# A change to a kernel

A Trainium2 kernel in raw Bass. Each change is traced through the code before it is run; then its result is given, and at the end why.

## The inputs

From the reference program:

~~~python
D_MODEL = 1024
BATCH = 1
SEQ = 512
DEPTH = 1
GRID_W = 64
CTX_LEN = 256
EPS = 1e-6
NA_HEADS = 8
HEAD_DIM = 64
NA_WIDTH = NA_HEADS * HEAD_DIM
NA_ROWS = 8
NA_COLS = 16
ROPE_THETA = 10000.0
SSD_HEADS = 8
SSD_HEAD_DIM = 64
SSD_WIDTH = SSD_HEADS * SSD_HEAD_DIM
SSD_GROUPS = 2
SSD_STATE = 128
SSD_CONV = 3
SSD_CHUNK = 128
GN = SSD_GROUPS * SSD_STATE
XBC_WIDTH = SSD_WIDTH + 2 * GN
MIX_WIDTH = NA_WIDTH + SSD_WIDTH
IN_WIDTH = 3 * NA_WIDTH + SSD_WIDTH + XBC_WIDTH + 2 * SSD_HEADS
D_FF = 2816
FFN_CONV = 3
DEPTH_2 = 2
N_META = 16
ATT_BLOCK = 128
ATT_HEADS = 16
ATT_HEAD_DIM = 64
DN_HEADS = 8
DN_HEAD_DIM = 128
DN_CONV = 4
DN_CHUNK = 64
FFN_DIM = 2816
N_ATTN_LAYERS = (DEPTH_2 + 1) // 2
N_DN_LAYERS = DEPTH_2 // 2
ATT_HD = ATT_HEADS * ATT_HEAD_DIM
DN_HD = DN_HEADS * DN_HEAD_DIM
ATT_IN = 4 * ATT_HD + ATT_HEADS
DN_IN = 4 * DN_HD + 2 * DN_HEADS
NEG = -1e30
_drawn_inputs = setup_inputs
def setup_inputs(seed=0):
    out = dict(first_inputs(seed))
    for name, value in second_inputs(seed + 1).items():
        if name != "x":
            out[name + "_2"] = value
    return out
def setup_inputs(seed=0):
    import zlib
    import numpy as np
    out = dict(_drawn_inputs(seed))
    spreads = {}
    factors = {'rpb': 3.511, 'ssd_conv_b': 7.49, 'ssd_d': 4.266, 'ffn_conv_b': 8.0}
    for name, (base, spread) in spreads.items():
        noise = np.random.default_rng([zlib.crc32(name.encode()), seed]).standard_normal(out[name].shape)
        drawn = base * np.exp(spread * noise) if base else spread * noise
        out[name] = __import__('jax').numpy.asarray(drawn.astype(out[name].dtype))
    for name, factor in factors.items():
        out[name] = (out[name] * factor).astype(out[name].dtype)
    return out
~~~

## The kernel

This version passes the check below. Parts that the changes do not touch are left out, as marked.

~~~python
from collections import deque, namedtuple
from contextlib import ExitStack
import numpy as np
import concourse.bass as bass
from concourse import mybir
F = mybir.dt.float32
R = mybir.dt.float32r
ALU = mybir.AluOpType
ACT = mybir.ActivationFunctionType
AX = mybir.AxisListType
D = 1024
KD = D // 128
S = 512
# ... lines 14 to 23 left out
NRAW = 3
# ... lines 25 to 52 left out
class Signals:
# ... lines 54 to 58 left out
    def mark(self, sem, *event):
        self.count[sem] += 1
        self.value[(sem, *event)] = self.count[sem]
    def at(self, sem, *event):
        return self.value[(sem, *event)]
    def up(self, sem, *event):
        self.sent[sem] += 1
        assert self.value[(sem, *event)] >= self.sent[sem], (sem, event)
        return self.handles[sem]
# ... lines 68 to 70 left out
    def up(self):
        self.n += 1
        return self.sem
# ... lines 74 to 76 left out
    def wait_ge(self, sem, value):
        if self.met.get(sem.name, 0) < value:
            self.eng.wait_ge(sem, value)
            self.met[sem.name] = value
Panel = namedtuple("Panel", "stage m kc spans w k0 c0 group")
# ... lines 82 to 88 stand in the diff
SIGNALS = {}
def program(nc, io):
    ctx = ExitStack()
    with ctx:
        handles = {n: ctx.enter_context(nc.semaphore(n)) for n in SEMS}
        sig = Signals(handles)
        at, up = sig.at, sig.up
# ... lines 96 to 98 left out
        def sbt(stack, name, shape, dt=F):
            return stack.enter_context(nc.sbuf_tensor("t_" + name, shape, dt))
        ps = [ctx.enter_context(nc.psum_tensor(f"ps{i}", [128, 512], F)) for i in range(8)]
        MUL, ADD, SUB = ALU.mult, ALU.add, ALU.subtract
# ... lines 103 to 110 left out
        def put(kind, *ix, banks=0, of=4):
            plan.append((kind, *ix))
            if banks:
                banks_at[(kind, *ix)] = [next_bank(rings[of]) for _ in range(banks)]
            for name in SIGNALS.get(kind, "").split():
                sem, _, tag = name.partition("/")
                sig.mark(sem, kind, *ix, *([tag] if tag else []))
        def bank(*item):
            return banks_at[item]
# ... lines 120 to 124 left out
        small = sbt(ctx, "small", [128, 48])
# ... lines 126 to 130 left out
        raw = [sbt(ctx, f"raw{i}", [128, KD, 128]) for i in range(NRAW)]
# ... lines 132 to 137 left out
        def col(name, i=0, n=1):
            a = COL[name][0] + i
            return vec[:, a:a + n]
# ... lines 141 to 216 left out
        state = {"load": 0, "raw": 0, "cut": 0}
# ... lines 218 to 237 left out
        def flush(before=1 << 30, now=1 << 30):
# ... lines 239 to 360 left out
        def root_of(n, src, ready, scale, dst, hold=(), sums=True):
# ... lines 362 to 381 left out
        def norm_tensor(pe, w, held, free):
# ... lines 383 to 393 left out
            def spread(u):
# ... lines 395 to 398 left out
                for b, some in zip(bank("spread", u), parts_of(n)):
                    held(b)
                    a0 = some[0][1][0]
# ... lines 402 to 413 left out
        def norm_scalar(ac, w):
# ... lines 415 to 427 left out
            def roots_(u):
# ... lines 429 to 439 left out
                if rest:
                    ins = ac.activation(x[0:rest, full:full + 1], src[0:rest, full:full + 1], ACT.Sqrt, scale=scale,
                                        bias=eps[0:rest, 0:1])
                ins.then_inc(up("rooted", "roots", u), 1)
            def spread(u):
                n, _, _, _, dst, hold, _ = norms[u]
# ... lines 446 to 463 left out
        def norm_vector(dv, w):
# ... lines 465 to 472 left out
            def spread(u):
                n, _, _, _, dst, hold, _ = norms[u]
# ... lines 475 to 480 left out
                a0, wide = some[0][1][0], some[-1][1][0] + some[-1][1][1] - some[0][1][0]
                dv.tensor_copy(dst[:, a0:a0 + wide], ps[b][:, 0:wide]).then_inc(up("rstd_d", "spread", u), 1)
# ... lines 483 to 485 left out
        def sync_load(sp, w):
            def load(r):
                kind, i = stream[r]
                if r >= NRAW:
                    was, k = stream[r - NRAW]
# ... lines 491 to 553 left out
        NW = S + CT + 1
        s1 = ExitStack()
        zs = sbt(s1, "zs", [128, 4, S])
        xbc = sbt(s1, "xbc", [128, 8, NW])
        dts = sbt(s1, "dts", [128, 6, 16])
# ... lines 559 to 668 left out
        def front_scalar(ac, w):
            def turn_x(i):
                _, n, dst, t0 = comes[i]
# ... lines 672 to 692 left out
            def norm1(c):
                for x, a in (("x", (0, S, 0)), ("c", (S, S + CT, 1))):
                    i, _ = sqb_at["norm1", c, x]
                    w.wait_ge(s.normed, at("normed", "norm1", c, x))
                    ac.activation(hh[:, c, a[0]:a[1]], sqb[i][:, 0:a[1] - a[0]], ACT.Identity,
                                  bias=mod[:, c, a[2]:a[2] + 1], scale=1.0).then_inc(up("hi_set", "norm1", c, x), 1)
# ... lines 699 to 760 left out
        bias = sbt(sc, "nab", [128, 4, 256])
# ... lines 762 to 907 left out
        def softplus_low(dv, w, st, x, a, *of):
            dv.tensor_scalar(a, x, -1.0, None, MUL).then_inc(st.up(), 1)
            w.wait_ge(st.sem, st.n)
            dv.tensor_tensor(a, a, x, ALU.min).then_inc(up("sp_in", *of, "0"), 1)
        def softplus_one(dv, w, a, b, exped, *of):
            w.wait_ge(s.sp_out, at("sp_out", *exped, "0"))
            dv.tensor_scalar(a, b, 1.0, None, ADD).then_inc(up("sp_in", *of, "1"), 1)
        def softplus_end(dv, w, st, out, x, a, b, c, logged, *of):
            w.wait_ge(s.sp_out, at("sp_out", *logged, "1"))
# ... lines 917 to 930 left out
            dv.tensor_tensor(out, a, c, ADD).then_inc(up("sp_done", *of), 1)
        def first_scalar(ac, w):
            def take_qk(j):
# ... lines 934 to 936 left out
                if i >= 2:
                    w.wait_ge(s.roped, at("roped", "rope", i - 2, "3"))
# ... lines 939 to 961 left out
            def take_z(j):
                m, spans = panels[j].m, evac(j)
                w.wait_ge(s.mm_done, at("mm_done", j))
                ac.activation(zs[:, m, :], spans[0][0], ACT.Copy).then_inc(up("took_a", "take", j), 1)
            def silu_x(g):
                y = xbc[:, 4 * g:4 * g + 4, :]
                w.wait_ge(s.conved, at("conved", "conv", 4 * g + 3))
                ac.activation(y, y, ACT.Silu).then_inc(up("act_fn", "silu_x", g), 1)
            def silu_z():
                w.wait_ge(s.took_a, at("took_a", "take", end_of("z") - 1))
                ac.activation(zs[:, :, :], zs[:, :, :], ACT.Silu).then_inc(up("act_fn", "silu_z"), 1)
# ... lines 973 to 977 left out
            def turn_v(i):
                b, = bank("turn_v", i)
                w.wait_ge(s.turned, at("turned", "turn_v", i))
                w.wait_ge(s.sp_done, at("sp_done", "softplus", 0))
                ac.activation(V[:, i, :], ps[b][:, :], ACT.Copy).then_inc(up("copied", "turn_v", i), 1)
            def na_scores(i):
                x = sco[i % NSC]
                w.wait_ge(s.maxed, at("maxed", "na_scores", i))
                ac.activation(x[:, :], x[:, :], ACT.Exp, bias=mx[:, i:i + 1],
                              accum_out=rs[:, i:i + 1]).then_inc(up("exped", "na_scores", i), 1)
            def na_turn(i):
                b, = bank("na_turn", i)
                w.wait_ge(s.turned, at("turned", "na_turn", i))
                if i >= 2:
                    w.wait_ge(s.weighed, at("weighed", "na_values", i - 2))
# ... lines 993 to 996 left out
        def first_vector(dv, w, st):
            recip_at = {}
            def rope(i):
                b, = bank("rope", i)
                p = rope_j(i)
                dst = qT[:, i, :] if i < 4 else kT[:, i - 4, 0:S]
                w.wait_ge(s.multiplied, at("multiplied", "rope", i))
                w.wait_ge(s.sin_in, 16)
                w.wait_ge(s.cos_in, 16)
                if i >= 2:
                    w.wait_ge(s.roped, at("roped", "rope", i - 2, "3"))
                dv.tensor_tensor(rt[i % 2], ps[b][:, :], sinr, MUL).then_inc(up("roped", "rope", i, "1"), 1)
                dv.tensor_tensor(qs[i % 2], qs[i % 2], cosr, MUL).then_inc(up("roped", "rope", i, "2"), 1)
                w.wait_ge(s.roped, at("roped", "rope", i, "2"))
                dv.tensor_tensor(permuted(dst), natural(qs[i % 2]), natural(rt[i % 2]),
                                 ADD).then_inc(up("roped", "rope", i, "3"), 1)
# ... lines 1013 to 1031 left out
            def conv(m):
                u, y = pad[m % 2], xbc[:, m, :]
                w.wait_ge(s.took_a, at("took_a", "take", xbc_j + m))
                dv.tensor_scalar(y, u[:, 0:NW], col("conv_w0", m), col("conv_b", m), MUL, ADD).then_inc(st.up(), 1)
# ... lines 1036 to 1041 left out
            def na_scores(i):
# ... lines 1043 to 1045 left out
                w.wait_ge(s.scored, at("scored", "na_scores", i))
# ... lines 1047 to 1055 left out
            def na_turn(i):
                w.wait_ge(s.exped, at("exped", "na_scores", i))
                dv.reciprocal(rs[:, i:i + 1], rs[:, i:i + 1]).then_inc(st.up(), 1)
                recip_at[i] = st.n
            def na_values(i):
                h, j = divmod(i, 4)
                b, = bank("na_values", i)
                w.wait_ge(s.weighed, at("weighed", "na_values", i))
# ... lines 1064 to 1068 left out
        def first_gpsimd(po, w, st):
            def na_scores(i):
                h, j = divmod(i, 4)
                x0 = 8 * (KS[j] - 16 * j + 16)
                w.wait_ge(s.rel_in, 16 * (h + 1))
# ... lines 1074 to 1076 left out
                po.tensor_tensor(bias[:, j, :], rel[:, x0:x0 + 256], mask[:, j, :],
# ... lines 1078 to 1082 left out
        mh = sbt(sa, "mh", [128, KD, S], R)
        ml = sbt(sa, "ml", [128, KD, S], R)
        sb_ = ExitStack()
        xtm = rows_of(kT).rearrange("p (c n) -> p c n", n=512)
        Btm = sbt(sb_, "Btm", [128, 6, 256])
        Hst = sbt(sb_, "Hst", [128, 2, 4, 512])
        Hrun = vflat[:, 2048:3072].rearrange("p (d n) -> p d n", d=2)
# ... lines 1090 to 1106 stand in the diff
        STATES = [(d, ORDERS[d][n], n == 0) for n in range(5) for d in range(2)]
        sa = ExitStack()
        fhh = sbt(sa, "fhh", [128, KD, S], R)
        fhl = sbt(sa, "fhl", [128, KD, S], R)
        fh = sbt(sa, "fh", [128, 8, S], R)
        fl = sbt(sa, "fl", [128, 8, S], R)
        gp = [sbt(sa, f"gp{i}", [128, S + 2]) for i in range(2)]
        gy = [sbt(sa, f"gy{i}", [128, S]) for i in range(2)]
        sa.close()
# ... lines 1116 to 1156 stand in the diff
            put_square(SQ_SSD, m)
        put_busy(NORM_SSD, 0, 9)
        put_roots(NORM_SSD)
        put_busy(NORM_SSD, 1, 1)
        put_spread(NORM_SSD)
        put_busy(NORM_SSD, 2, 2)
        for m in range(4):
            put("mixs", m)
            sig.mark("lo_pool" if m % 2 else "lo_dve", "mixs", m)
        def mixs_low(m):
            return ("lo_pool" if m % 2 else "lo_dve", "mixs", m)
# ... lines 1168 to 1202 left out
        def heads(x):
            return x.rearrange("p (h d) -> p h d", d=64)
        def over(x, n):
            return x.unsqueeze(2).broadcast_to([128, x.shape[1], n])
        def four(a):
            return a.rearrange("p (e n) -> p e n", e=4)
        def scan_tensor(pe, w, held, free):
            def mix(j):
                b, = bank("mix", j)
# ... lines 1212 to 1214 left out
                    ins = pe.transpose(ps[b][:, 128 * m:128 * m + 128], otm[:, j, 128 * m:128 * m + 128], C("ident"))
                ins.then_inc(up("turned", "mix", j), 1)
                free[b] = [(s.lo_dve, at("lo_dve", "mix", j))]
            def rates1():
                b, b2 = bank("rates1")
# ... lines 1220 to 1232 stand in the diff
                held(b)
                w.wait_ge(s.act_fn, at("act_fn", "silu_x", 1))
                for m in range(4):
                    ins = pe.transpose(ps[b][:, 128 * m:128 * m + 128], xbc[:, m, TOK[c]:TOK[c] + 128], C("ident"))
                ins.then_inc(up("turned", "turn_s", c, "0"), 1)
                held(b2)
                for m in range(2):
                    ins = pe.transpose(ps[b2][:, 128 * m:128 * m + 128], xbc[:, 4 + m, TOK[c]:TOK[c] + 128],
                                       C("ident"))
                ins.then_inc(up("turned", "turn_s", c, "1"), 1)
                free[b] = [(s.copied, at("copied", "turn_s", c, "0"))]
                free[b2] = [(s.copied, at("copied", "turn_s", c, "1"))]
            def state_(k):
                d, c, _ = STATES[k]
                b, = bank("state", k)
                held(b)
                name = "pool_x" if d else "scaled"
                w.wait_ge(handles[name], at(name, "state", k))
# ... lines 1251 to 1257 stand in the diff
                c, g = divmod(u, 2)
                b, *bs = bank("prep", u)
                held(b)
                w.wait_ge(s.act_fn, at("act_fn", "silu_x", 1))
                pe.matmul(ps[b][:, 0:128], xbc[:, 4 + g, TOK[c]:TOK[c] + 128], xbc[:, 6 + g, TOK[c]:TOK[c] + 128],
                          start=True, stop=True).then_inc(up("multiplied", "prep", u, "cb"), 1)
                free[b] = [(s.scaled, at("scaled", "prep", u, "cb"))]
                for d, b in enumerate(bs):
                    held(b)
                    for e in range(4):
                        hd = 8 * d + 4 * g + e
                        ins = pe.matmul(ps[b][:, 128 * e:128 * e + 128], dA[:, c, hd:hd + 1].to_broadcast([128, 128]),
                                        C(TRI[d]), start=True, stop=True)
                    ins.then_inc(up("multiplied", "prep", u, str(d)), 1)
                    free[b] = [(s.exped, at("exped", "prep", u, f"c{d}"))]
            def yout(u):
                c, g = divmod(u, 2)
                b, = bank("yout", u)
                held(b)
# ... lines 1277 to 1283 stand in the diff
                    for d in range(2):
                        x = 2 * (u % 2) + d
                        pe.matmul(o, x1[c % 2][:, d, 64 * hd:64 * hd + 64], Ms[x][:, 128 * e:128 * e + 128],
                                  start=d == 0, stop=False)
                        ins = pe.matmul(o, Hst[:, d, c, 64 * hd:64 * hd + 64], Cs[x][:, 128 * e:128 * e + 128],
                                        start=False, stop=d == 1)
                ins.then_inc(up("weighed", "yout", u), 1)
                free[b] = [(s.scaled, at("scaled", "yout", u, "a1"))]
            return {"mix": mix, "rates1": rates1, "turn_s": turn_s, "state": state_, "prep": prep, "yout": yout}
        def scan_scalar(ac, w):
            def mix(j):
                b, = bank("mix", j)
                w.wait_ge(s.turned, at("turned", "mix", j))
                for m in range(4):
                    src = ps[b][:, 128 * m:128 * m + 128].rearrange("p (w r) -> p r w", r=8)
# ... lines 1299 to 1307 stand in the diff
                ac.activation(wend[:, :, :], wend[:, :, :], ACT.Exp).then_inc(up("exped", "rates1", "we"), 1)
            def turn_s(c):
                b, b2 = bank("turn_s", c)
                w.wait_ge(s.turned, at("turned", "turn_s", c, "0"))
# ... lines 1312 to 1327 stand in the diff
            def mixs(m):
                w.wait_ge(s.normed, at("normed", "mixs", m))
                ac.activation(mh[:, 4 + m, :], zs[:, m, :], ACT.Copy).then_inc(up("hi_set", "mixs", m), 1)
            def norm2(c):
                i, _ = sqb_at["norm2", c]
                w.wait_ge(s.normed, at("normed", "norm2", c))
                ac.activation(fhh[:, c, :], sqb[i][:, 0:S], ACT.Identity, bias=mod[:, SH2 + c, 0:1],
                              scale=1.0).then_inc(up("hi_set", "norm2", c), 1)
            def take_up1(j):
# ... lines 1337 to 1341 left out
                w.wait_ge(s.pool_x, at("pool_x", "gp_zero"))
# ... lines 1343 to 1345 left out
            def fconv(f):
                w.wait_ge(s.conved, at("conved", "fconv", f))
                ac.activation(gy[f % 2][:, :], gy[f % 2][:, :], ACT.Silu).then_inc(up("act_fn", "fconv", f), 1)
            def glu(f):
                g = next(i for i, (g0, gn) in enumerate(GROUPS) if f < g0 + gn)
                j = first_of("up1", g) + 2 * (f - GROUPS[g][0]) + 1
                w.wait_ge(s.took_d, at("took_d", "take", j))
# ... lines 1353 to 1359 stand in the diff
                b, = bank("mix", j)
                w.wait_ge(s.hi_set, at("hi_set", "mix", j))
                for m in range(4):
                    src = ps[b][:, 128 * m:128 * m + 128].rearrange("p (w r) -> p r w", r=8)
                    hv = mh[:, m, 0:S].rearrange("p (r w) -> p r w", w=64)[:, :, 16 * j:16 * j + 16]
# ... lines 1365 to 1381 stand in the diff
            def state_(k):
                d, c, _ = STATES[k]
                if d:
# ... lines 1385 to 1393 stand in the diff
                b, = bank("state", k)
                if first:
# ... lines 1396 to 1410 stand in the diff
                w.wait_ge(s.multiplied, at("multiplied", "prep", u, "cb"))
                if u >= 2:
                    w.wait_ge(s.scaled, at("scaled", "prep", u - 2, "m1"))
                for d in range(2):
                    ins = dv.tensor_tensor(CBm[u % 2][:, d, :], ps[b][:, 0:128], C(TRI[d]), MUL)
# ... lines 1416 to 1436 stand in the diff
                                     MUL).then_inc(up("scaled", "prep", u, f"m{d}"), 1)
            def yout(u):
                c, g = divmod(u, 2)
# ... lines 1440 to 1458 stand in the diff
                if m % 2 == 0:
                    w.wait_ge(s.hi_set, at("hi_set", "mixs", m))
                    w.wait_ge(s.normed, at("normed", "mixs", m))
                    dv.tensor_tensor(ml[:, 4 + m, :], zs[:, m, :], mh[:, 4 + m, :].bitcast(F),
                                     SUB).then_inc(up("lo_dve", "mixs", m), 1)
            def take_gated(j):
# ... lines 1465 to 1468 left out
                if p.stage == "down1":
                    was = wo_j + p.m if p.group == 0 else first_of("down1", p.group - 1) + p.m
                    w.wait_ge(s.took_d, at("took_d", "take", was))
# ... lines 1472 to 1474 left out
            def gain2():
                w.wait_ge(s.mod_set, at("mod_set", "modset", 23))
                dv.scalar_tensor_tensor(out=gain1[:, 2, :], in0=mod[:, SC2:SC2 + 8, 0], scalar=1.0,
                                        in1=col("norm2_w", 0, 8), op0=ADD, op1=MUL).then_inc(up("scaled", "gain2"), 1)
            def norm2(c):
                i, last = sqb_at["norm2", c]
                w.wait_ge(s.rstd_a, at("rstd_a", "spread", NORM_1))
# ... lines 1482 to 1488 left out
                dv.scalar_tensor_tensor(out=fhl[:, c, :], in0=sqb[i][:, 0:S], scalar=mod[:, SH2 + c, 0:1],
                                        in1=fhh[:, c, :].bitcast(F), op0=ADD,
                                        op1=SUB).then_inc(up("lo_dve", "norm2", c), 1)
            def fconv(f):
# ... lines 1493 to 1499 left out
                dv.tensor_scalar(y, u[:, 0:S], col("fconv_w0", f), col("fconv_b", f), MUL, ADD).then_inc(st.up(), 1)
# ... lines 1501 to 1506 left out
            def take_up1(j):
# ... lines 1508 to 1512 left out
                w.wait_ge(s.act_fn, at("act_fn", "fconv", f))
                dv.tensor_tensor(gy[f % 2][:, :], gy[f % 2][:, :], evac(j)[0][0],
                                 MUL).then_inc(up("took_d", "take", j), 1)
            def glu(f):
                g = next(i for i, (g0, gn) in enumerate(GROUPS) if f < g0 + gn)
                k = f - GROUPS[g][0]
                w.wait_ge(s.hi_set, at("hi_set", "glu", f))
# ... lines 1520 to 1526 stand in the diff
            def x1_(c):
                i = c % 2
                w.wait_ge(s.copied, at("copied", "turn_s", c, "0"))
                if c >= 2:
                    w.wait_ge(s.weighed, at("weighed", "yout", 2 * (c - 2) + 1))
                for d in range(2):
                    ins = po.tensor_tensor(heads(x1[i][:, d, :]), heads(xtm[:, c, :]),
                                           over(dts[:, c, 8 * d:8 * d + 8], 64), MUL)
                ins.then_inc(up("pool_x", "x1", c), 1)
            def state_(k):
                d, c, _ = STATES[k]
                if not d:
# ... lines 1539 to 1547 stand in the diff
                for d in range(2):
                    x = 2 * (u % 2) + d
                    w.wait_ge(s.exped, at("exped", "prep", u, f"c{d}"))
                    po.tensor_tensor(four(Cs[x][:, :]), four(Cs[x][:, :]),
                                     xbc[:, 6 + g, TOK[c]:TOK[c] + 128].unsqueeze(1).broadcast_to([128, 4, 128]),
                                     MUL).then_inc(up("pool_x", "prep", u, f"c{d}"), 1)
            def mixs(m):
                if m % 2:
                    w.wait_ge(s.hi_set, at("hi_set", "mixs", m))
                    po.tensor_tensor(ml[:, 4 + m, :], zs[:, m, :], mh[:, 4 + m, :].bitcast(F),
                                     SUB).then_inc(up("lo_pool", "mixs", m), 1)
            def gp_zero():
                w.wait_ge(s.scaled, at("scaled", "gain2"))
                po.memset(gp[0][:, :], 0.0)
                po.memset(gp[1][:, :], 0.0).then_inc(up("pool_x", "gp_zero"), 1)
# ... lines 1563 to 1566 left out
        s1 = ExitStack()
# ... lines 1568 to 1573 left out
        sb_ = ExitStack()
# ... lines 1575 to 1604 left out
        s1 = ExitStack()
# ... lines 1606 to 1609 left out
        sb_ = ExitStack()
# ... lines 1611 to 1731 left out
        KEYS = tiles_of(L)
        P_AT = [0, 528, 928, 1200, 1344]
# ... lines 1734 to 1968 left out
        for c0 in range(0, KD, 4):
# ... lines 1970 to 1993 left out
        def forget_tensor(pe, w, held, free):
# ... lines 1995 to 2033 left out
            def row_max(p, i):
                n, a, wide = ASPLIT[i]
                t0, tn = TILES[n]
                bs = bank("row_max", p, i)
# ... lines 2038 to 2057 left out
            def turn_max(p):
                bs = bank("turn_max", p)
                w.wait_ge(s.maxed, at("maxed", "row_max", p, 5))
                for b, some in zip(bs, (TILES[0:3], TILES[3:5])):
                    held(b)
                    for t0, tn in some:
                        a0 = some[0][0]
# ... lines 2065 to 2068 left out
            def weights(p, i):
                k, q0, wide = BSPLIT[i]
                t0, tn = KEYS[k]
                bs = bank("weights", p, i)
# ... lines 2073 to 2086 left out
            def mixing(p, half):
# ... lines 2088 to 2093 left out
                ks = [k for k, (t0, _) in enumerate(KEYS) if t0 < q0 + wide]
# ... lines 2095 to 2109 left out
        def roots_scalar(ac, w, u, src, w_, scale):
# ... lines 2111 to 2113 left out
            return ac.activation(x[0:rest, full:full + w_], src[0:rest, full:full + w_], ACT.Sqrt, scale=scale,
                                 bias=eps[0:rest, 0:1])
        def forget_scalar(ac, w):
# ... lines 2117 to 2173 left out
            def weights(p, i):
                k, q0, wide = BSPLIT[i]
                t0, tn = KEYS[k]
                c0 = P_AT[k] + q0 - t0
# ... lines 2178 to 2181 left out
                for e, b in enumerate(bank("weights", p, i)):
                    ins = ac.activation(pT[e][0:tn, c0:c0 + wide], ps[b][0:tn, 0:wide], ACT.Exp,
                                        bias=ckey[0:tn, k, 2 * p + e:2 * p + e + 1])
# ... lines 2185 to 2206 left out
        def scaled_by_rstd(dv, w, j, a, part_=slice(0, 128)):
# ... lines 2208 to 2211 left out
        def forget_vector(dv, w, st):
# ... lines 2213 to 2234 left out
                dv.tensor_tensor_scan(cT[:, :], one, cT[:, :], 0.0, MUL, ADD).then_inc(up("scaled", "cumulated"), 1)
# ... lines 2236 to 2304 left out
            def take_down(j):
# ... lines 2306 to 2309 left out
                was = first_of(p.stage, p.group - 1) + p.m
# ... lines 2311 to 2384 left out
        def stream_tensor(pe, w, held, free):
            def rows(a, h):
                bs = bank("rows", a, h)
# ... lines 2388 to 2469 left out
                    po.tensor_tensor(xa[c], xa[c], STEPS[q][0][c], ADD).then_inc(up("pool_x", "x", q, c), 1)
# ... lines 2471 to 2483 left out
        class Unit:
# ... lines 2485 to 2499 left out
            def small(self, k):
# ... lines 2501 to 2533 left out
        def delta_tensor(pe, w, held, free):
# ... lines 2535 to 2548 left out
            def l2_rows(G):
                bs = bank("l2_rows", G)
# ... lines 2551 to 2995 left out
                    dv.tensor_copy(Sd[G][:, :], ps[b2][:, :]).then_inc(up("h_run", "uj", G, n), 1)
# ... lines 2997 to 3003 left out
                dv.tensor_tensor(Sd[G][:, :], Sd[G][:, :], ps[b2][:, :], ADD).then_inc(up("h_run", "uj", G, n), 1)
# ... lines 3005 to 3016 left out
                dv.tensor_tensor(y, y, ogT[:, m, :], MUL).then_inc(up("scaled", "fmul", G, e), 1)
# ... lines 3018 to 3034 left out
                po.tensor_tensor(u.qv, u.qv, u.ex(), MUL).then_inc(up("pool_x", "ub", G, n), 1)
# ... lines 3036 to 3042 left out
                po.tensor_tensor(y, y, ogT[:, m, :], MUL).then_inc(up("pool_x", "fmul", G, e), 1)
# ... lines 3044 to 3133 left out
    for j, ks in enumerate([0, 8, 24, 32]):
# ... lines 3135 to 3196 left out
~~~

## The check

Each version is built for the chip and then run in the instruction-level simulator with its race detector on. The run must end, and the outputs must be finite and agree with the reference within bounds. A version can fail by a data race, a semaphore race, a deadlock, NaN or inf, wrong values, a read of memory that it has not written, or a refusal by the build. The simulator fills memory that was never written with NaN and refuses most reads of bytes that still belong to an earlier tile.

## Change 1, to the kernel above

~~~diff
--- before.py
+++ after.py
@@ -82,7 +82,7 @@
 SEMS = (
     "act_fn ada_mm biased conved copied cos_in cs_ready cst_in dve_step eps_set exped h_run hi_set inverted "
     "lev_in lo_dve lo_pool mask_in maxed mm_done mod_mm mod_part mod_set multiplied normed out_d pool_step pool_x "
-    "rel_in rooted roped rstd_a rstd_d saved scaled scored sin_in sp_done sp_in sp_out spread sq_dve sq_pool "
+    "rel_in rooted roped rstd_a rstd_d scaled scored sin_in sp_done sp_in sp_out spread sq_dve sq_pool "
     "squared step_x summed took_a took_d turned vec_in weighed wh_cut wl_dve wl_pool "
 ).split()
 Sems = namedtuple("Sems", SEMS)
@@ -1090,17 +1090,18 @@
         x1 = [qT[:, 2 * i:2 * i + 2, :] for i in range(2)]
         dA = sbt(sb_, "dA", [128, 6, 16])
         cumc = sbt(sb_, "cumc", [128, 6, 16])
+        ncum = sbt(sb_, "ncum", [128, 6, 16])
         wend = sbt(sb_, "wend", [128, 6, 16])
         cdec = sbt(sb_, "cdec", [128, 6, 16])
         CBm = [sbt(sb_, f"CBm{i}", [128, 2, 128]) for i in range(2)]
         seg = [sbt(sb_, f"seg{i}", [128, 512]) for i in range(2)]
         Ms = [sbt(sb_, f"Ms{i}", [128, 512]) for i in range(4)]
         Cs = [sbt(sb_, f"Cs{i}", [128, 512]) for i in range(4)]
-        yt = [sbt(sb_, f"yt{i}", [128, 128]) for i in range(2)]
+        yt = sbt(sb_, "yt", [128, 2, 128])
         sb_.close()
         sa.close()
         s1.close()
-        xw = Ms[2:4]
+        xw = Ms
         TOK = [128 * i for i in range(4)] + [S + 1, S + 129]
         ORDERS = [[4, 5, 0, 1, 2, 3], [5, 4, 3, 2, 1, 0]]
         TRI = ["upper", "lower"]
@@ -1116,41 +1117,37 @@
         operand["wo"], operand["up1"], operand["down1"] = (mh, ml), (fhh, fhl), (fh, fl)
         SIGNALS.update({
             "mix": "turned hi_set lo_dve",
-            "rates1": "act_fn scaled/dA multiplied/cum scaled/cum multiplied/tot scaled/raw exped/cd exped/we scaled/we",
+            "steps1": "act_fn scaled", "rates1": "multiplied/cum scaled/neg scaled/pos multiplied/tot scaled/raw exped/cd exped/we scaled/we",
             "turn_s": "turned/0 turned/1 copied/0 copied/1",
-            "prep": "multiplied/cb multiplied/0 multiplied/1 scaled/cb scaled/0 scaled/1 exped/s0 exped/c0 exped/s1"
-                    " exped/c1 scaled/m0 scaled/m1 pool_x/c0 pool_x/c1",
-            "x1": "pool_x", "save": "saved", "state": "multiplied", "run": "h_run",
-            "yout": "weighed scaled/a0 scaled/b0 scaled/a1 scaled/b1",
+            "prep": "multiplied/cb multiplied/0 multiplied/1 scaled/cb scaled/0 scaled/1 exped/s0 exped/c0 exped/s1 exped/c1"
+                    " scaled/m0 scaled/m1 pool_x/c0 pool_x/c1",
+            "x1": "pool_x", "state": "multiplied", "run": "h_run",
+            "yout": "weighed scaled/a0 scaled/a1 scaled/b",
             "mixs": "normed hi_set", "gain2": "scaled", "norm2": "normed hi_set lo_dve",
             "gp_zero": "pool_x", "fconv": "conved act_fn", "glu": "hi_set lo_dve",
         })
+        put("steps1")
         for j in range(4):
             put("mix", j, banks=1, of=8)
         put("rates1", banks=2, of=8)
-        for c in range(6):
-            put("turn_s", c, banks=2, of=8)
         def put_prep(u):
             if u % 2 == 0:
                 put("x1", u // 2)
             put("prep", u, banks=3, of=8)
+        for turned, ks in (((4, 5), (0, 1)), ((0,), (2, 3)), ((3,), (4, 5)), ((1, 2), (6, 7, 8, 9))):
+            for c in turned:
+                put("turn_s", c, banks=2, of=8)
+            for k in ks:
+                sig.mark("pool_x" if k % 2 else "scaled", "state", k)
+                put("state", k, banks=1, of=8)
+                put("run", k)
         put_prep(0)
-        for n in range(6):
-            for d in range(2):
-                c = ORDERS[d][n]
-                if c < 4:
-                    put("save", d, c)
-                if n < 5:
-                    k = 2 * n + d
-                    sig.mark("pool_x" if d else "scaled", "state", k)
-                    put("state", k, banks=1, of=8)
-                    put("run", k)
         for u in range(8):
             if u < 7:
                 put_prep(u + 1)
             put("yout", u, banks=1, of=8)
         SQ_SSD = square_sum(S, rstd[:, 0:S], lambda m: zs[:, m, :],
-                            lambda m: [("scaled", "yout", 7, "b1")], lambda m: "sq_dve",
+                            lambda m: [("scaled", "yout", 7, "b")], lambda m: "sq_dve",
                             [("biased", "na_scores", 31)])
         NORM_SSD = root_of(S, rstd[:, 0:S], ("sq_dve", "square", SQ_SSD, 3), 1.0 / 512, rstd[:, 0:S])
         for m in range(4):
@@ -1220,13 +1217,13 @@
                 held(b)
                 held(b2)
                 v = ps[b][:, 0:96].rearrange("p (c h) -> p c h", h=16)
-                w.wait_ge(s.scaled, at("scaled", "rates1", "dA"))
+                w.wait_ge(s.scaled, at("scaled", "steps1"))
                 pe.matmul(v[:, :, 0:8], C("upper"), dA[:, :, 0:8], start=True, stop=True)
                 pe.matmul(v[:, :, 8:16], C("lower"), dA[:, :, 8:16], start=True,
                           stop=True).then_inc(up("multiplied", "rates1", "cum"), 1)
                 pe.matmul(ps[b2][:, 0:96].rearrange("p (c h) -> p c h", h=16), C("ones"), dA[:, :, :], start=True,
                           stop=True).then_inc(up("multiplied", "rates1", "tot"), 1)
-                free[b] = [(s.scaled, at("scaled", "rates1", "cum"))]
+                free[b] = [(s.scaled, at("scaled", "rates1", "pos"))]
                 free[b2] = [(s.exped, at("exped", "rates1", "cd"))]
             def turn_s(c):
                 b, b2 = bank("turn_s", c)
@@ -1251,7 +1248,7 @@
                 w.wait_ge(s.copied, at("copied", "turn_s", c, "1"))
                 for g in range(2):
                     ins = pe.matmul(ps[b][:, 256 * g:256 * g + 256], Btm[:, c, 128 * g:128 * g + 128],
-                                    xw[k % 2][:, 256 * g:256 * g + 256], start=True, stop=True)
+                                    xw[k % 4][:, 256 * g:256 * g + 256], start=True, stop=True)
                 ins.then_inc(up("multiplied", "state", k), 1)
                 free[b] = [(s.h_run, at("h_run", "run", k))]
             def prep(u):
@@ -1277,7 +1274,7 @@
                 w.wait_ge(s.pool_x, at("pool_x", "prep", u, "c1"))
                 w.wait_ge(s.scaled, at("scaled", "prep", u, "m1"))
                 for d in range(2):
-                    w.wait_ge(s.saved, at("saved", "save", d, c))
+                    w.wait_ge(s.h_run, at("h_run", "run", 2 * ORDERS[d].index(c) - 2 + d))
                 for e in range(4):
                     o = ps[b][64 * (e % 2):64 * (e % 2) + 64, 128 * (e // 2):128 * (e // 2) + 128]
                     hd = 4 * g + e
@@ -1299,9 +1296,10 @@
                     dst = mh[:, m, 0:S].rearrange("p (r w) -> p r w", w=64)[:, :, 16 * j:16 * j + 16]
                     ins = ac.activation(dst, src, ACT.Copy)
                 ins.then_inc(up("hi_set", "mix", j), 1)
+            def steps1():
+                w.wait_ge(s.vec_in, 16)
+                ac.activation(small[:, 16:32], col("a_log", 0, 16), ACT.Exp).then_inc(up("act_fn", "steps1"), 1)
             def rates1():
-                w.wait_ge(s.vec_in, 16)
-                ac.activation(small[:, 16:32], col("a_log", 0, 16), ACT.Exp).then_inc(up("act_fn", "rates1"), 1)
                 v = ps[bank("rates1")[1]][:, 0:96].rearrange("p (c h) -> p c h", h=16)
                 w.wait_ge(s.scaled, at("scaled", "rates1", "raw"))
                 ac.activation(cdec[:, :, :], v, ACT.Exp).then_inc(up("exped", "rates1", "cd"), 1)
@@ -1312,16 +1310,16 @@
                 ac.activation(xtm[:, c, :], ps[b][:, :], ACT.Copy).then_inc(up("copied", "turn_s", c, "0"), 1)
                 w.wait_ge(s.turned, at("turned", "turn_s", c, "1"))
                 ac.activation(Btm[:, c, :], ps[b2][:, 0:256], ACT.Copy).then_inc(up("copied", "turn_s", c, "1"), 1)
-            def save(d, c):
-                k = next(i for i in reversed(range(10)) if STATES[i][0] == d and
-                         ORDERS[d].index(STATES[i][1]) < ORDERS[d].index(c))
-                w.wait_ge(s.h_run, at("h_run", "run", k))
-                ac.activation(Hst[:, d, c, :], Hrun[:, d, :], ACT.Copy).then_inc(up("saved", "save", d, c), 1)
             def prep(u):
+                c, g = divmod(u, 2)
                 for d, b in enumerate(bank("prep", u)[1:]):
                     x = 2 * (u % 2) + d
                     w.wait_ge(s.scaled, at("scaled", "prep", u, str(d)))
-                    ac.activation(seg[d][:, :], seg[d][:, :], ACT.Exp).then_inc(up("exped", "prep", u, f"s{d}"), 1)
+                    for e in range(4):
+                        hd = 8 * d + 4 * g + e
+                        ins = ac.activation(seg[d][:, 128 * e:128 * e + 128], seg[d][:, 128 * e:128 * e + 128], ACT.Exp,
+                                            bias=ncum[:, c, hd:hd + 1])
+                    ins.then_inc(up("exped", "prep", u, f"s{d}"), 1)
                     if u >= 2:
                         w.wait_ge(s.weighed, at("weighed", "yout", u - 2))
                     ac.activation(Cs[x][:, :], ps[b][:, :], ACT.Exp).then_inc(up("exped", "prep", u, f"c{d}"), 1)
@@ -1353,7 +1351,7 @@
                 if g:
                     w.wait_ge(s.mm_done, at("mm_done", end_of("down1", g - 1) - 1))
                 ac.activation(fh[:, f - GROUPS[g][0], :], gy[f % 2][:, :], ACT.Copy).then_inc(up("hi_set", "glu", f), 1)
-            return {"mix": mix, "rates1": rates1, "turn_s": turn_s, "save": save, "prep": prep, "mixs": mixs,
+            return {"mix": mix, "steps1": steps1, "rates1": rates1, "turn_s": turn_s, "prep": prep, "mixs": mixs,
                     "norm2": norm2, "fconv": fconv, "glu": glu}, {"up1": take_up1}
         def scan_vector(dv, w, st):
             def mix(j):
@@ -1365,17 +1363,19 @@
                     lv = ml[:, m, 0:S].rearrange("p (r w) -> p r w", w=64)[:, :, 16 * j:16 * j + 16]
                     ins = dv.tensor_tensor(lv, src, hv.bitcast(F), SUB)
                 ins.then_inc(up("lo_dve", "mix", j), 1)
+            def steps1():
+                w.wait_ge(s.act_fn, at("act_fn", "steps1"))
+                dv.scalar_tensor_tensor(out=dA[:, :, :], in0=dts[:, :, :], scalar=-1.0,
+                                        in1=small[:, 16:32].unsqueeze(1).broadcast_to([128, 6, 16]), op0=MUL,
+                                        op1=MUL).then_inc(up("scaled", "steps1"), 1)
             def rates1():
                 v = [ps[b][:, 0:96].rearrange("p (c h) -> p c h", h=16) for b in bank("rates1")]
-                w.wait_ge(s.act_fn, at("act_fn", "rates1"))
-                dv.scalar_tensor_tensor(out=dA[:, :, :], in0=dts[:, :, :], scalar=-1.0,
-                                        in1=small[:, 16:32].unsqueeze(1).broadcast_to([128, 6, 16]), op0=MUL,
-                                        op1=MUL).then_inc(up("scaled", "rates1", "dA"), 1)
                 w.wait_ge(s.multiplied, at("multiplied", "rates1", "cum"))
-                dv.tensor_copy(cumc[:, :, :], v[0]).then_inc(up("scaled", "rates1", "cum"), 1)
+                dv.tensor_scalar(ncum[:, :, :], v[0], -1.0, None, MUL).then_inc(up("scaled", "rates1", "neg"), 1)
+                dv.tensor_copy(cumc[:, :, :], v[0]).then_inc(up("scaled", "rates1", "pos"), 1)
                 w.wait_ge(s.multiplied, at("multiplied", "rates1", "tot"))
-                w.wait_ge(s.scaled, at("scaled", "rates1", "cum"))
-                dv.tensor_tensor(wend[:, :, :], v[1], cumc[:, :, :], SUB).then_inc(up("scaled", "rates1", "raw"), 1)
+                w.wait_ge(s.scaled, at("scaled", "rates1", "neg"))
+                dv.tensor_tensor(wend[:, :, :], v[1], ncum[:, :, :], ADD).then_inc(up("scaled", "rates1", "raw"), 1)
                 w.wait_ge(s.exped, at("exped", "rates1", "we"))
                 dv.tensor_tensor(wend[:, :, :], wend[:, :, :], dts[:, :, :],
                                  MUL).then_inc(up("scaled", "rates1", "we"), 1)
@@ -1385,9 +1385,9 @@
                     return
                 w.wait_ge(s.copied, at("copied", "turn_s", c, "0"))
                 w.wait_ge(s.scaled, at("scaled", "rates1", "we"))
-                if k >= 2:
-                    w.wait_ge(s.multiplied, at("multiplied", "state", k - 2))
-                dv.tensor_tensor(heads(xw[0][:, :]), heads(xtm[:, c, :]), over(wend[:, c, 0:8], 64),
+                if k >= 4:
+                    w.wait_ge(s.multiplied, at("multiplied", "state", k - 4))
+                dv.tensor_tensor(heads(xw[k % 4][:, :]), heads(xtm[:, c, :]), over(wend[:, c, 0:8], 64),
                                  MUL).then_inc(up("scaled", "state", k), 1)
             def run(k):
                 d, c, first = STATES[k]
@@ -1396,15 +1396,15 @@
                     w.wait_ge(s.multiplied, at("multiplied", "state", k))
                     dv.tensor_copy(Hrun[:, d, :], ps[b][:, :]).then_inc(up("h_run", "run", k), 1)
                     return
+                n = k // 2
+                was = Hrun[:, d, :] if n == 1 else Hst[:, d, c, :]
+                now = Hst[:, d, ORDERS[d][n + 1], :]
                 w.wait_ge(s.h_run, at("h_run", "run", k - 2))
                 w.wait_ge(s.exped, at("exped", "rates1", "cd"))
-                if c < 4:
-                    w.wait_ge(s.saved, at("saved", "save", d, c))
-                dv.tensor_tensor(heads(Hrun[:, d, :]), heads(Hrun[:, d, :]), over(cdec[:, c, 8 * d:8 * d + 8], 64),
-                                 MUL).then_inc(st.up(), 1)
+                dv.tensor_tensor(heads(now), heads(was), over(cdec[:, c, 8 * d:8 * d + 8], 64), MUL).then_inc(st.up(), 1)
                 w.wait_ge(st.sem, st.n)
                 w.wait_ge(s.multiplied, at("multiplied", "state", k))
-                dv.tensor_tensor(Hrun[:, d, :], Hrun[:, d, :], ps[b][:, :], ADD).then_inc(up("h_run", "run", k), 1)
+                dv.tensor_tensor(now, now, ps[b][:, :], ADD).then_inc(up("h_run", "run", k), 1)
             def prep(u):
                 c, g = divmod(u, 2)
                 b, *bs = bank("prep", u)
@@ -1416,21 +1416,20 @@
                 ins.then_inc(up("scaled", "prep", u, "cb"), 1)
                 for d, b in enumerate(bs):
                     w.wait_ge(s.multiplied, at("multiplied", "prep", u, str(d)))
-                    w.wait_ge(s.scaled, at("scaled", "rates1", "cum"))
+                    w.wait_ge(s.scaled, at("scaled", "rates1", "pos"))
                     if u:
                         w.wait_ge(s.scaled, at("scaled", "prep", u - 1, f"m{d}"))
-                    for e in range(4):
-                        hd = 8 * d + 4 * g + e
-                        ins = dv.tensor_scalar(seg[d][:, 128 * e:128 * e + 128], ps[b][:, 128 * e:128 * e + 128],
-                                               cumc[:, c, hd:hd + 1], 0.0, SUB, ALU.min)
-                    ins.then_inc(up("scaled", "prep", u, str(d)), 1)
+                    a = 8 * d + 4 * g
+                    dv.tensor_tensor(four(seg[d][:, :]), four(ps[b][:, :]),
+                                     cumc[:, c, a:a + 4].unsqueeze(2).broadcast_to([128, 4, 128]),
+                                     ALU.min).then_inc(up("scaled", "prep", u, str(d)), 1)
                 w.wait_ge(s.scaled, at("scaled", "prep", u, "cb"))
                 for d in range(2):
                     x = 2 * (u % 2) + d
                     w.wait_ge(s.exped, at("exped", "prep", u, f"s{d}"))
                     if u >= 2:
                         w.wait_ge(s.weighed, at("weighed", "yout", u - 2))
-                    if u == 1:
+                    if u < 2:
                         w.wait_ge(s.multiplied, at("multiplied", "state", 9))
                     dv.tensor_tensor(four(Ms[x][:, :]), four(seg[d][:, :]),
                                      CBm[u % 2][:, d, :].unsqueeze(1).broadcast_to([128, 4, 128]),
@@ -1440,19 +1439,19 @@
                 b, = bank("yout", u)
                 w.wait_ge(s.weighed, at("weighed", "yout", u))
                 w.wait_ge(s.act_fn, at("act_fn", "silu_z"))
+                if u:
+                    w.wait_ge(s.scaled, at("scaled", "yout", u - 1, "b"))
                 for j in range(2):
                     m = 2 * g + j
-                    dst = zs[:, m, 128 * c:128 * c + 128]
-                    if u:
-                        w.wait_ge(s.scaled, at("scaled", "yout", u - 1, f"b{j}"))
-                    dv.scalar_tensor_tensor(out=yt[j][:, :], in0=xbc[:, m, TOK[c]:TOK[c] + 128],
-                                            scalar=col("ssd_d", m), in1=ps[b][:, 128 * j:128 * j + 128], op0=MUL,
+                    dv.scalar_tensor_tensor(out=yt[:, j, :], in0=xbc[:, m, TOK[c]:TOK[c] + 128], scalar=col("ssd_d", m),
+                                            in1=ps[b][:, 128 * j:128 * j + 128], op0=MUL,
                                             op1=ADD).then_inc(up("scaled", "yout", u, f"a{j}"), 1)
-                    w.wait_ge(s.scaled, at("scaled", "yout", u, f"a{j}"))
-                    dv.tensor_tensor(dst, dst, yt[j][:, :], MUL).then_inc(up("scaled", "yout", u, f"b{j}"), 1)
+                dst = zs[:, 2 * g:2 * g + 2, 128 * c:128 * c + 128]
+                w.wait_ge(s.scaled, at("scaled", "yout", u, "a1"))
+                dv.tensor_tensor(dst, dst, yt[:, :, :], MUL).then_inc(up("scaled", "yout", u, "b"), 1)
             def mixs(m):
                 w.wait_ge(s.rstd_a, at("rstd_a", "spread", NORM_SSD))
-                w.wait_ge(s.scaled, at("scaled", "yout", 7, "b1"))
+                w.wait_ge(s.scaled, at("scaled", "yout", 7, "b"))
                 w.wait_ge(s.squared, at("squared", "square", SQ_SSD, 3))
                 dv.scalar_tensor_tensor(out=zs[:, m, :], in0=zs[:, m, :], scalar=col("ssd_norm_w", m),
                                         in1=rstd[:, 0:S], op0=MUL, op1=MUL).then_inc(up("normed", "mixs", m), 1)
@@ -1520,7 +1519,7 @@
                 w.wait_ge(s.took_d, at("took_d", "take", first_of("up1", g) + 2 * k + 1))
                 dv.tensor_tensor(fl[:, k, :], gy[f % 2][:, :], fh[:, k, :].bitcast(F),
                                  SUB).then_inc(up("lo_dve", "glu", f), 1)
-            return {"mix": mix, "rates1": rates1, "state": state_, "run": run, "prep": prep, "yout": yout,
+            return {"mix": mix, "steps1": steps1, "rates1": rates1, "state": state_, "run": run, "prep": prep, "yout": yout,
                     "mixs": mixs, "gain2": gain2, "norm2": norm2, "fconv": fconv, "glu": glu}, {
                 "wo": take_gated, "down1": take_gated, "up1": take_up1}
         def scan_gpsimd(po, w, st):
@@ -1539,9 +1538,9 @@
                     return
                 w.wait_ge(s.copied, at("copied", "turn_s", c, "0"))
                 w.wait_ge(s.scaled, at("scaled", "rates1", "we"))
-                if k >= 2:
-                    w.wait_ge(s.multiplied, at("multiplied", "state", k - 2))
-                po.tensor_tensor(heads(xw[1][:, :]), heads(xtm[:, c, :]), over(wend[:, c, 8:16], 64),
+                if k >= 4:
+                    w.wait_ge(s.multiplied, at("multiplied", "state", k - 4))
+                po.tensor_tensor(heads(xw[k % 4][:, :]), heads(xtm[:, c, :]), over(wend[:, c, 8:16], 64),
                                  MUL).then_inc(up("pool_x", "state", k), 1)
             def prep(u):
                 c, g = divmod(u, 2)
~~~

### Trace

1. The hunks, in order.
- `SEMS`: `saved` is removed.
- Buffers: `ncum` [128,6,16] is added, `yt` becomes one [128,2,128] tensor, and `xw` becomes all four `Ms`.
- Signals and plan: `steps1` comes before `mix`, `save` goes, `turn_s` interleaves with `state`/`run`, and `put_prep(0)` moves behind the states.
- `SQ_SSD` and `mixs` wait on `"b"`.
- PE: `rates1` waits on `steps1`, with bank b free at `pos`. `state_` uses `xw[k % 4]`. `yout` waits on `h_run`.
- ACT: `steps1` is split off, `save` is gone, and `prep` makes four Exp per direction with bias `ncum`.
- DVE: `steps1`, `rates1`, `state_`, `run` into `Hst`, `prep` with one min, `Ms` guard `u < 2`, and a merged product in `yout`.
- Pool: `xw[k % 4]` with a wait on k-4.

2. Does each state find its transposed chunk? `ORDERS[0]` is 4,5,0,1,2,3 and `ORDERS[1]` is 5,4,3,2,1,0. States 0 and 1 use chunks 4 and 5; 2 and 3 use 5 and 4; 4 and 5 use 0 and 3; 6 to 9 use 1,2,2,1. The plan turns 4,5, then 0, then 3, then 1,2. Each turn stands before its user, and users wait on `at("copied", "turn_s", c, "0")` or `"1"`. No queue waits on a later plan item here.

3. Do marks match increments? For `scaled` on DVE the order is steps1, neg, pos, raw, we, states 0,2,..8, then prep cb,0,1,m0,m1. The marks have that order, because `sig.mark` for even k sits in the loop after `rates1` and before `put_prep(0)`. `pool_x` goes states 1,3,..9, x1(0), prep c0,c1, which the Pool functions follow. `exped` goes s0,c0,s1,c1, and ACT issues the same order. `yout` marks a0,a1,b and DVE increments a0,a1,b. All counts agree.

4. Does `run` leave the state that the old copy saved? k=0: `Hrun[0]` receives chunk 4. k=2: n=1, c=5, `was` is `Hrun[0]`, `now` is `Hst[0,0]`: decay by `cdec[5]`, plus state 2 (chunk 5). This is the state before chunk 0. k=4: c=0, `was` is `Hst[0,0]`, `now` is `Hst[0,1]`. k=8: c=2, `now` is `Hst[0,3]`. Direction 1: k=3 fills `Hst[1,3]`, k=5 fills `Hst[1,2]`, k=9 fills `Hst[1,0]`. All eight slots are written once. The read of `was` follows `h_run` of k-2, and the add follows `w.wait_ge(st.sem, st.n)`, which covers the same-engine read after write.

5. Does PE read the right `Hst`? The index is `2 * ORDERS[d].index(c) - 2 + d`. c=0: 2 and 9. c=1: 4 and 7. c=3: 8 and 3. Those are exactly the runs that filled those slots. Since nothing overwrites a slot afterwards, the lost `saved` waits guard nothing any more.

6. Can an `xw` slot be overwritten early? k=0..3 take Ms0..3. k=4 waits on `multiplied` of state 0, k=5 of state 1, k=9 of state 5. Even k is DVE, odd k is Pool, so each slot has one writer engine. Then prep 0 writes Ms0 and Ms1 and prep 1 writes Ms2 and Ms3. `if u < 2:` waits on state 9, the last reader of Ms1, and PE matmuls complete in program order, so states 6, 7 and 8 are covered too. This closes.

7. Rates: `ncum` = -cum after `neg`, `cumc` after `pos`. `wend` is `v[1] + ncum`, the old total minus cum, after waits on `tot` and `neg`. Both reads of bank b precede `pos`, at which PE may reuse it. ACT reads b2 only after `scaled raw`, so DVE and ACT do not meet on that bank; `cd` frees it.

8. Is the segment formula kept? Old: exp(min(p - cum, 0)). New: min(p, cum), then Exp with bias -cum, which is the same quantity. Its argument stays at or below 0, so no overflow arises. The broadcast takes `cumc[:, c, a:a + 4]` with a = 8d+4g, for e = 0..3; ACT uses the same hd. One input is PSUM and one SBUF, a legal pair on VectorE. The bias is a [128,1] fp32 SBUF operand, legal on ACT. `ncum` is finished before `scaled prep d`, because the count includes `neg`.

9. Do the four ACT instructions race? They touch disjoint 128-column slices of `seg[d]`; only the last increments. The Trainium skill on TensorE says ScalarE is strict FIFO, and the DVE consumer waits on that last `s{d}`. DVE rewrites `seg[d]` in the next u only after `m{d}`, itself after the Exp. For the PSUM bank, ACT reads for `Cs` only after DVE's min on it has incremented; DVE is then on the other direction's bank. No collision.

10. `yout`: before the first write to `yt`, DVE waits on `b` of u-1, the last read of `yt`. a0 and a1 write halves 0 and 1. The product waits on `a1`, whose count includes a0. `zs[:, 2 * g:2 * g + 2, ...]` has shape [128,2,128], matching `yt`, and covers m = 2g and 2g+1 as before. Bank release at `a1` follows the last PSUM read. u=7 ends with `b`, which both the squares and `mixs` await.

11. `steps1` before `mix`: who last used the bytes of `dA` and `small[:, 16:32]`? ACT writes `small` after `vec_in`; DVE waits on `act_fn steps1` before reading. `dts` is complete, since ACT's `turn_v` waited on `sp_done` earlier in its queue. `dA` lies in `sb_`, whose addresses may overlap the attention buffers. Formerly its write stood behind DVE's `mix` items, hence behind PE's transposes of `otm`. Now it stands behind DVE's own `na_values(31)`, which waited on `weighed`; PE's last reads of probabilities and values are over, as are ACT's copies and Pool's bias work that fed them.

12. What remains is `otm`, read by PE in `mix`. If `otm` shared bytes with `dA`, the early write would be unordered. The allocation line of `otm` is left out, so no overlap can be shown. The printed lines leave this as a risk.

13. Are all later writes into `sb_` still ordered? ACT's first `Btm` and `xtm` writes follow PE's turns, behind its mixes. DVE and Pool wait on `copied` before `Ms`. `Hst` writes come later still. `Hrun` over `vT` follows state 0. The early `dA` is the sole write into `sb_` moved before the mixes.

14. PE queue after the reorder: state 9 waits only on Pool and its bank; prep 0 follows. DVE's wait on state 9 in prep 0 refers to an earlier PE item. Bank holds name consumers earlier in the plan than the reuse. No cycle is visible.

15. Weighing: states, counts, banks, slot reuse and arithmetic close. The riskiest new access is the early `dA` write; `w.wait_ge(s.act_fn, at("act_fn", "steps1"))`, together with DVE's earlier wait on `weighed`, orders it behind other engines' attention work but not behind the reads of `otm`. If it fails, a data race there is the likeliest form. The forecast is a pass.

Verdict before the run: it passes the check (chance of passing: 80 in 100).

### Result

The version passed the check.

## Why change 1 passed

A near version produced NaN or inf:

~~~text
NonfiniteError: dt.float32@ps4_set+256:[[512, 128], [1, 128]]_acted has 259 nonfinite elements, 1.580810546875%
~~~

From that version to this one (the hunks that bear on the fault; 4 others are left out):

~~~diff
--- before.py
+++ after.py
@@ -1090,4 +1090,5 @@
         x1 = [qT[:, 2 * i:2 * i + 2, :] for i in range(2)]
         dA = sbt(sb_, "dA", [128, 6, 16])
+        cumc = sbt(sb_, "cumc", [128, 6, 16])
         ncum = sbt(sb_, "ncum", [128, 6, 16])
         wend = sbt(sb_, "wend", [128, 6, 16])
@@ -1117,10 +1118,10 @@
         SIGNALS.update({
             "mix": "turned hi_set lo_dve",
-            "steps1": "act_fn scaled", "rates1": "multiplied/cum scaled/cum multiplied/tot scaled/raw exped/cd exped/we scaled/we",
+            "steps1": "act_fn scaled", "rates1": "multiplied/cum scaled/neg scaled/pos multiplied/tot scaled/raw exped/cd exped/we scaled/we",
             "turn_s": "turned/0 turned/1 copied/0 copied/1",
-            "prep": "multiplied/cb multiplied/0 multiplied/1 scaled/cb exped/s0 exped/c0 exped/s1 exped/c1"
+            "prep": "multiplied/cb multiplied/0 multiplied/1 scaled/cb scaled/0 scaled/1 exped/s0 exped/c0 exped/s1 exped/c1"
                     " scaled/m0 scaled/m1 pool_x/c0 pool_x/c1",
             "x1": "pool_x", "state": "multiplied", "run": "h_run",
-            "yout": "weighed scaled/a0 scaled/b0 scaled/a1 scaled/b1",
+            "yout": "weighed scaled/a0 scaled/a1 scaled/b",
             "mixs": "normed hi_set", "gain2": "scaled", "norm2": "normed hi_set lo_dve",
             "gp_zero": "pool_x", "fconv": "conved act_fn", "glu": "hi_set lo_dve",
@@ -1314,10 +1315,8 @@
                 for d, b in enumerate(bank("prep", u)[1:]):
                     x = 2 * (u % 2) + d
-                    w.wait_ge(s.multiplied, at("multiplied", "prep", u, str(d)))
-                    if u:
-                        w.wait_ge(s.scaled, at("scaled", "prep", u - 1, f"m{d}"))
+                    w.wait_ge(s.scaled, at("scaled", "prep", u, str(d)))
                     for e in range(4):
                         hd = 8 * d + 4 * g + e
-                        ins = ac.activation(seg[d][:, 128 * e:128 * e + 128], ps[b][:, 128 * e:128 * e + 128], ACT.Exp,
+                        ins = ac.activation(seg[d][:, 128 * e:128 * e + 128], seg[d][:, 128 * e:128 * e + 128], ACT.Exp,
                                             bias=ncum[:, c, hd:hd + 1])
                     ins.then_inc(up("exped", "prep", u, f"s{d}"), 1)
@@ -1373,7 +1372,8 @@
                 v = [ps[b][:, 0:96].rearrange("p (c h) -> p c h", h=16) for b in bank("rates1")]
                 w.wait_ge(s.multiplied, at("multiplied", "rates1", "cum"))
-                dv.tensor_scalar(ncum[:, :, :], v[0], -1.0, None, MUL).then_inc(up("scaled", "rates1", "cum"), 1)
+                dv.tensor_scalar(ncum[:, :, :], v[0], -1.0, None, MUL).then_inc(up("scaled", "rates1", "neg"), 1)
+                dv.tensor_copy(cumc[:, :, :], v[0]).then_inc(up("scaled", "rates1", "pos"), 1)
                 w.wait_ge(s.multiplied, at("multiplied", "rates1", "tot"))
-                w.wait_ge(s.scaled, at("scaled", "rates1", "cum"))
+                w.wait_ge(s.scaled, at("scaled", "rates1", "neg"))
                 dv.tensor_tensor(wend[:, :, :], v[1], ncum[:, :, :], ADD).then_inc(up("scaled", "rates1", "raw"), 1)
                 w.wait_ge(s.exped, at("exped", "rates1", "we"))
@@ -1408,5 +1408,5 @@
             def prep(u):
                 c, g = divmod(u, 2)
-                b = bank("prep", u)[0]
+                b, *bs = bank("prep", u)
                 w.wait_ge(s.multiplied, at("multiplied", "prep", u, "cb"))
                 if u >= 2:
@@ -1415,4 +1415,13 @@
                     ins = dv.tensor_tensor(CBm[u % 2][:, d, :], ps[b][:, 0:128], C(TRI[d]), MUL)
                 ins.then_inc(up("scaled", "prep", u, "cb"), 1)
+                for d, b in enumerate(bs):
+                    w.wait_ge(s.multiplied, at("multiplied", "prep", u, str(d)))
+                    w.wait_ge(s.scaled, at("scaled", "rates1", "pos"))
+                    if u:
+                        w.wait_ge(s.scaled, at("scaled", "prep", u - 1, f"m{d}"))
+                    a = 8 * d + 4 * g
+                    dv.tensor_tensor(four(seg[d][:, :]), four(ps[b][:, :]),
+                                     cumc[:, c, a:a + 4].unsqueeze(2).broadcast_to([128, 4, 128]),
+                                     ALU.min).then_inc(up("scaled", "prep", u, str(d)), 1)
                 w.wait_ge(s.scaled, at("scaled", "prep", u, "cb"))
                 for d in range(2):
@@ -1423,7 +1432,7 @@
                     if u < 2:
                         w.wait_ge(s.multiplied, at("multiplied", "state", 9))
-                    dv.scalar_tensor_tensor(out=four(Ms[x][:, :]), in0=four(seg[d][:, :]), scalar=1.0,
-                                            in1=CBm[u % 2][:, d, :].unsqueeze(1).broadcast_to([128, 4, 128]),
-                                            op0=ALU.min, op1=MUL).then_inc(up("scaled", "prep", u, f"m{d}"), 1)
+                    dv.tensor_tensor(four(Ms[x][:, :]), four(seg[d][:, :]),
+                                     CBm[u % 2][:, d, :].unsqueeze(1).broadcast_to([128, 4, 128]),
+                                     MUL).then_inc(up("scaled", "prep", u, f"m{d}"), 1)
             def yout(u):
                 c, g = divmod(u, 2)
~~~

The place most easily broken is the segment exponential in `prep`. The cumulative difference is positive in the masked half of each block, so it must be capped before Exp.

The passing version does this on DVE: `dv.tensor_tensor(four(seg[d][:, :]), four(ps[b][:, :]), cumc[...]..., ALU.min)` leaves min(p, cum). ACT waits on `at("scaled", "prep", u, str(d))` and then adds `bias=ncum[:, c, hd:hd + 1]`, which is -cum. The argument is therefore at most 0 and Exp at most 1, the same quantity as the old `SUB, ALU.min` against 0.0.

The near version let ACT take Exp straight from `ps[b]` with that bias and capped afterwards with `scalar=1.0`, `op0=ALU.min`. Its message names a 128 by 128 block of a PSUM tensor after activation, `_acted`, with 259 nonfinite elements; 259 of 16384 is the printed 1.5808 percent. That fits one 128-column Exp overflowing before the late cap; which `u` and direction is not printed. The late cap would have turned inf into 1, but the check also fails nonfinite values on the way. That rule comes from the stated check and the message. Whether that version's final output would have been finite is not shown.

Elsewhere, each `Hst` slot is filled by exactly one `run`, and `yout` waits on that `run`.

On a chip. No chip run of this version is shown, and a pass in the simulator leaves that open.

The trace in hindsight. Step 8 decided it: the argument of Exp "stays at or below 0", which is exactly what the near version lacked.

Step 9 is false in "DVE is then on the other direction's bank": that fits only d=0. After `scaled prep 1`, DVE goes on to the `Ms` products in SBUF. The conclusion of no collision stands.

Step 4 says that all eight slots "are written once". Each slot is filled by one `run`, but by two DVE writes, the decay product and then the add in place. The step's conclusion stands, because only the add raises `h_run`.

Steps 11 and 12 rested on left-out allocation and attention lines. The pass settles for the checker that the early `dA` write raised no race. The bank reuse of step 14 rested on the left-out `next_bank` and `held`, and the pass settles it likewise. Step 15 ranked the `dA` write as riskiest, while the near run shows that the place of the cap mattered.

To carry over. When a clamp and a subtraction around Exp are split between engines, check that the bound is applied before Exp on every element, masked ones included, because a cap after Exp still leaves inf as an intermediate that this check refuses.
